# Attention unit order across PE, ACT and DVE, and a new pairing of gate and projection jobs and weight slabs

A Trainium2 kernel in raw Bass, reviewed for correctness before it was run.

## The reference

~~~python
import math
import jax, jax.numpy as jnp
from jax import lax
import numpy as np
D_MODEL = 1024
BATCH = 1
SEQ = 512
DEPTH = 2
DEC_BATCH = 8
DEC_SEQ = 16
PAST_LEN = 512
CHUNK = 64
WINDOW = 128
N_WIN_CHUNKS = WINDOW // CHUNK
HEAD_DIM = 64
HEADS_A = 8
KV_HEADS_A = 2
GROUP = HEADS_A // KV_HEADS_A
SWA_SCALE = HEAD_DIM ** -0.5
HEADS_B = 8
Q_LORA = 384
KV_LORA = 128
NOPE_DIM = 64
ROPE_DIM = 32
V_DIM = 64
MLA_SCALE = (NOPE_DIM + ROPE_DIM) ** -0.5
ROPE_THETA = 10000.0
Q_BLOCK = 128
IN_SPLITS = (HEADS_A * HEAD_DIM, KV_HEADS_A * HEAD_DIM, KV_HEADS_A * HEAD_DIM, Q_LORA, KV_LORA, ROPE_DIM)
IN_W = sum(IN_SPLITS)
NUM_BUCKETS = 32
MAX_DIST = 128
D_FF = 2816
CONV_W = 3
ALPHA = (2 * DEPTH) ** 0.25
BETA = (8 * DEPTH) ** -0.25
LN_EPS = 1e-5
RMS_EPS = 1e-6
kernel_name = 'hybrid_swa_mla_convglu_stream_step'
f32 = jnp.float32
def _layer_norm(x, g, b):
    xf = x.astype(f32)
    mu = jnp.mean(xf, -1, keepdims=True)
    var = jnp.mean(jnp.square(xf - mu), -1, keepdims=True)
    return ((xf - mu) * lax.rsqrt(var + LN_EPS) * g.astype(f32) + b.astype(f32)).astype(x.dtype)
def _rms_norm(x, g):
    xf = x.astype(f32)
    return (xf * lax.rsqrt(jnp.mean(xf * xf, -1, keepdims=True) + RMS_EPS) * g.astype(f32)).astype(x.dtype)
def _rope(x, pos):
    half = ROPE_DIM // 2
    inv = ROPE_THETA ** (-jnp.arange(half, dtype=f32) / half)
    ang = pos.astype(f32)[:, None] * inv[None, :]
    extra = x.ndim - 3
    cos = jnp.cos(ang).reshape(ang.shape[0], *([1] * extra), half)
    sin = jnp.sin(ang).reshape(ang.shape[0], *([1] * extra), half)
    x1 = x[..., :half].astype(f32)
    x2 = x[..., half:].astype(f32)
    return jnp.concatenate([x1 * cos - x2 * sin, x2 * cos + x1 * sin], -1).astype(x.dtype)
def _t5_bucket(rel):
    nb = NUM_BUCKETS // 2
    n = -rel
    ret = jnp.where(n < 0, nb, 0)
    n = jnp.abs(n)
    max_exact = nb // 2
    nf = jnp.maximum(n, 1).astype(f32)
    large = max_exact + (jnp.log(nf / max_exact) / math.log(MAX_DIST / max_exact) * (nb - max_exact)).astype(jnp.int32)
    large = jnp.minimum(large, nb - 1)
    return ret + jnp.where(n < max_exact, n, large)
def _t5_bias(rel, rel_bias):
    b = rel_bias[_t5_bucket(rel)]
    return jnp.moveaxis(b, -1, 0).reshape(KV_HEADS_A, GROUP, *rel.shape)
def _banded_sink_attention(q, kb, vb, bias, valid, sinks):
    s = jnp.einsum('bnqkgd,bnjkd->bnkgqj', q, kb).astype(f32) * SWA_SCALE + bias.astype(f32)
    if valid is not None:
        s = jnp.where(valid[None, :, None, None, None, :], s, -jnp.inf)
    sink = sinks.astype(f32).reshape(1, 1, KV_HEADS_A, GROUP, 1, 1)
    m = jnp.maximum(jnp.max(s, -1, keepdims=True), sink)
    p = jnp.exp(s - m)
    p = p / (jnp.sum(p, -1, keepdims=True) + jnp.exp(sink - m))
    return jnp.einsum('bnkgqj,bnjkd->bnqkgd', p.astype(vb.dtype), vb)
def _swa_prompt(qa, ka, va, sinks, rel_bias):
    B, S = qa.shape[:2]
    nc = S // CHUNK
    q = qa.reshape(B, nc, CHUNK, KV_HEADS_A, GROUP, HEAD_DIM)
    def band(t):
        tc = t.reshape(B, nc, CHUNK, KV_HEADS_A, HEAD_DIM)
        tp = jnp.pad(tc, ((0, 0), (N_WIN_CHUNKS, 0), (0, 0), (0, 0), (0, 0)))
        return jnp.concatenate([tp[:, i:i + nc] for i in range(N_WIN_CHUNKS + 1)], axis=2)
    J = (N_WIN_CHUNKS + 1) * CHUNK
    j = jnp.arange(J)
    rel = (j - N_WIN_CHUNKS * CHUNK)[None, :] - jnp.arange(CHUNK)[:, None]
    valid = (jnp.arange(nc)[:, None] - N_WIN_CHUNKS + j[None, :] // CHUNK) >= 0
    o = _banded_sink_attention(q, band(ka), band(va), _t5_bias(rel, rel_bias), valid, sinks)
    return o.reshape(B, S, HEADS_A * HEAD_DIM)
def _swa_sample(qa, ka, va, cache_k, cache_v, sinks, rel_bias):
    B, T = qa.shape[:2]
    k_all = jnp.concatenate([cache_k.astype(ka.dtype), ka], 1)
    v_all = jnp.concatenate([cache_v.astype(va.dtype), va], 1)
    rel = (jnp.arange(WINDOW + T) - WINDOW)[None, :] - jnp.arange(T)[:, None]
    o = _banded_sink_attention(qa[:, None], k_all[:, None], v_all[:, None], _t5_bias(rel, rel_bias), None, sinks)
    return o.reshape(B, T, HEADS_A * HEAD_DIM), k_all[:, -WINDOW:], v_all[:, -WINDOW:]
def _latent_attend(q_lat, q_rope, ckv, krope, mask):
    s = (jnp.einsum('bqhr,bkr->bhqk', q_lat, ckv) + jnp.einsum('bqhe,bke->bhqk', q_rope, krope)).astype(f32) * MLA_SCALE
    if mask is not None:
        s = jnp.where(mask[None, None], s, -jnp.inf)
    p = jax.nn.softmax(s, axis=-1).astype(ckv.dtype)
    return jnp.einsum('bhqk,bkr->bqhr', p, ckv)
def _mla_prompt(q_lat, q_rope, ckv, krope):
    B, S = q_lat.shape[:2]
    nqb = S // Q_BLOCK
    key_chunk = jnp.arange(S) // CHUNK
    ql = q_lat.reshape(B, nqb, Q_BLOCK, HEADS_B, KV_LORA).transpose(1, 0, 2, 3, 4)
    qr = q_rope.reshape(B, nqb, Q_BLOCK, HEADS_B, ROPE_DIM).transpose(1, 0, 2, 3, 4)
    starts = jnp.arange(nqb) * Q_BLOCK
    def block(args):
        ql_b, qr_b, start = args
        q_chunk = (start + jnp.arange(Q_BLOCK)) // CHUNK
        return _latent_attend(ql_b, qr_b, ckv, krope, key_chunk[None, :] <= q_chunk[:, None])
    out = lax.map(block, (ql, qr, starts))
    return out.transpose(1, 0, 2, 3, 4).reshape(B, S, HEADS_B, KV_LORA)
def _conv_ffn(x, conv_hist, w_up, conv_w, conv_b, w_down):
    u = x @ w_up
    a, b = u[..., :D_FF], u[..., D_FF:]
    a_ext = jnp.concatenate([conv_hist.astype(a.dtype), a], axis=1)
    a_conv = lax.conv_general_dilated(a_ext, conv_w[:, None, :].astype(a.dtype), (1,), 'VALID',
                                      dimension_numbers=('NWC', 'WIO', 'NWC'),
                                      feature_group_count=D_FF) + conv_b
    h = jax.nn.gelu(a_conv, approximate=False) * b
    return h @ w_down, a_ext[:, -(CONV_W - 1):]
def _layer(x, pos, cache, rel_bias, w_in, attn_sinks, q_norm, w_uq, kv_norm, w_uk, w_uv,
           w_proj_a, w_proj_b, w_gate, b_gate, w_out, ln1_g, ln1_b,
           w_up, conv_w, conv_b, w_down, ln2_g, ln2_b):
    B, T, _ = x.shape
    z = x @ w_in
    parts = []
    off = 0
    for w in IN_SPLITS:
        parts.append(z[..., off:off + w])
        off += w
    qa, ka, va, cq, ckv, kr = parts
    qa = qa.reshape(B, T, KV_HEADS_A, GROUP, HEAD_DIM)
    ka = ka.reshape(B, T, KV_HEADS_A, HEAD_DIM)
    va = va.reshape(B, T, KV_HEADS_A, HEAD_DIM)
    q = jnp.einsum('btr,rhe->bthe', _rms_norm(cq, q_norm), w_uq)
    q_rope = _rope(q[..., NOPE_DIM:], pos)
    q_lat = jnp.einsum('bthn,rhn->bthr', q[..., :NOPE_DIM], w_uk)
    ckv = _rms_norm(ckv, kv_norm)
    kr = _rope(kr, pos)
    if cache is None:
        y_a = _swa_prompt(qa, ka, va, attn_sinks, rel_bias)
        win_k, win_v = ka[:, -WINDOW:], va[:, -WINDOW:]
        o_lat = _mla_prompt(q_lat, q_rope, ckv, kr)
        conv_hist = jnp.zeros((B, CONV_W - 1, D_FF), x.dtype)
    else:
        c_k, c_v, c_ckv, c_kr, c_conv = cache
        y_a, win_k, win_v = _swa_sample(qa, ka, va, c_k, c_v, attn_sinks, rel_bias)
        o_lat = _latent_attend(q_lat, q_rope,
                               jnp.concatenate([c_ckv.astype(ckv.dtype), ckv], 1),
                               jnp.concatenate([c_kr.astype(kr.dtype), kr], 1), None)
        conv_hist = c_conv
    y_b = jnp.einsum('bthr,rhv->bthv', o_lat, w_uv).reshape(B, T, HEADS_B * V_DIM)
    g = jax.nn.sigmoid(x @ w_gate + b_gate)
    h = g[..., :D_MODEL] * (y_a @ w_proj_a) + g[..., D_MODEL:] * (y_b @ w_proj_b)
    x = _layer_norm(ALPHA * x + h @ w_out, ln1_g, ln1_b)
    f, conv_state = _conv_ffn(x, conv_hist, w_up, conv_w, conv_b, w_down)
    x = _layer_norm(ALPHA * x + f, ln2_g, ln2_b)
    return x, (win_k, win_v, ckv, kr, conv_state)
def setup_inputs(seed: int = 0) -> dict:
    key = jax.random.key(seed)
    ks = iter(jax.random.split(key, 32))
    def nrm(shape, scale):
        return jax.random.normal(next(ks), shape, f32) * scale
    L = DEPTH
    return {
        'x_prompt': nrm((BATCH, SEQ, D_MODEL), 1.0),
        'x_sample': nrm((DEC_BATCH, DEC_SEQ, D_MODEL), 1.0),
        'cache_swa_k': nrm((L, DEC_BATCH, WINDOW, KV_HEADS_A, HEAD_DIM), 1.0),
        'cache_swa_v': nrm((L, DEC_BATCH, WINDOW, KV_HEADS_A, HEAD_DIM), 1.0),
        'cache_mla_ckv': nrm((L, DEC_BATCH, PAST_LEN, KV_LORA), 1.0),
        'cache_mla_krope': nrm((L, DEC_BATCH, PAST_LEN, ROPE_DIM), 1.0),
        'state_conv': nrm((L, DEC_BATCH, CONV_W - 1, D_FF), 1.0),
        'rel_bias': nrm((NUM_BUCKETS, HEADS_A), 0.5),
        'w_in': nrm((L, D_MODEL, IN_W), D_MODEL ** -0.5),
        'attn_sinks': nrm((L, HEADS_A), 1.0),
        'q_norm': 1.0 + nrm((L, Q_LORA), 0.02),
        'w_uq': nrm((L, Q_LORA, HEADS_B, NOPE_DIM + ROPE_DIM), Q_LORA ** -0.5),
        'kv_norm': 1.0 + nrm((L, KV_LORA), 0.02),
        'w_uk': nrm((L, KV_LORA, HEADS_B, NOPE_DIM), KV_LORA ** -0.5),
        'w_uv': nrm((L, KV_LORA, HEADS_B, V_DIM), KV_LORA ** -0.5),
        'w_proj_a': nrm((L, HEADS_A * HEAD_DIM, D_MODEL), (HEADS_A * HEAD_DIM) ** -0.5),
        'w_proj_b': nrm((L, HEADS_B * V_DIM, D_MODEL), (HEADS_B * V_DIM) ** -0.5),
        'w_gate': nrm((L, D_MODEL, 2 * D_MODEL), D_MODEL ** -0.5),
        'b_gate': nrm((L, 2 * D_MODEL), 0.02),
        'w_out': nrm((L, D_MODEL, D_MODEL), D_MODEL ** -0.5 * BETA),
        'ln1_g': 1.0 + nrm((L, D_MODEL), 0.02),
        'ln1_b': nrm((L, D_MODEL), 0.02),
        'w_up': nrm((L, D_MODEL, 2 * D_FF), D_MODEL ** -0.5),
        'conv_w': nrm((L, CONV_W, D_FF), CONV_W ** -0.5),
        'conv_b': nrm((L, D_FF), 0.02),
        'w_down': nrm((L, D_FF, D_MODEL), D_FF ** -0.5 * BETA),
        'ln2_g': 1.0 + nrm((L, D_MODEL), 0.02),
        'ln2_b': nrm((L, D_MODEL), 0.02),
    }
def reference(x_prompt, x_sample, cache_swa_k, cache_swa_v, cache_mla_ckv, cache_mla_krope, state_conv,
              rel_bias, w_in, attn_sinks, q_norm, w_uq, kv_norm, w_uk, w_uv, w_proj_a, w_proj_b,
              w_gate, b_gate, w_out, ln1_g, ln1_b, w_up, conv_w, conv_b, w_down, ln2_g, ln2_b):
    pos_p = jnp.arange(x_prompt.shape[1], dtype=jnp.int32)
    pos_s = PAST_LEN + jnp.arange(x_sample.shape[1], dtype=jnp.int32)
    xp, xs = x_prompt, x_sample
    states_p, states_s = [], []
    for l in range(DEPTH):
        wl = (rel_bias, w_in[l], attn_sinks[l], q_norm[l], w_uq[l], kv_norm[l], w_uk[l], w_uv[l],
              w_proj_a[l], w_proj_b[l], w_gate[l], b_gate[l], w_out[l], ln1_g[l], ln1_b[l],
              w_up[l], conv_w[l], conv_b[l], w_down[l], ln2_g[l], ln2_b[l])
        xp, st_p = _layer(xp, pos_p, None, *wl)
        cache_l = (cache_swa_k[l], cache_swa_v[l], cache_mla_ckv[l], cache_mla_krope[l], state_conv[l])
        xs, st_s = _layer(xs, pos_s, cache_l, *wl)
        states_p.append(st_p)
        states_s.append(st_s)
    p_swa_k, p_swa_v, p_mla_ckv, p_mla_krope, p_conv = [jnp.stack(s) for s in zip(*states_p)]
    s_swa_k, s_swa_v, s_mla_ckv, s_mla_krope, s_conv = [jnp.stack(s) for s in zip(*states_s)]
    return (xp, xs, p_swa_k, p_swa_v, p_mla_ckv, p_mla_krope, p_conv,
            s_swa_k, s_swa_v, s_mla_ckv, s_mla_krope, s_conv)
_drawn_inputs = setup_inputs
def setup_inputs(seed=0):
    import zlib
    import numpy as np
    out = dict(_drawn_inputs(seed))
    spreads = {}
    factors = {'cache_mla_ckv': 2.826,
     'cache_mla_krope': 5.388,
     'rel_bias': 3.221,
     'attn_sinks': 8.0,
     'q_norm': 8.0,
     'kv_norm': 2.977,
     'b_gate': 8.0,
     'conv_b': 8.0}
    for name, (base, spread) in spreads.items():
        noise = np.random.default_rng([zlib.crc32(name.encode()), seed]).standard_normal(out[name].shape)
        drawn = base * np.exp(spread * noise) if base else spread * noise
        out[name] = __import__('jax').numpy.asarray(drawn.astype(out[name].dtype))
    for name, factor in factors.items():
        out[name] = (out[name] * factor).astype(out[name].dtype)
    return out
~~~

## The kernel before

This version passed the check below.

Parts that the change does not touch are left out, as marked.

~~~python
from contextlib import ExitStack
import numpy as np
import concourse.bass as bass
from concourse import mybir
F32 = mybir.dt.float32
F32R = mybir.dt.float32r
ALU = mybir.AluOpType
ACT = mybir.ActivationFunctionType
AX = mybir.AxisListType.X
P = 128
DEPTH, D, SEQ, NREQ, TDEC, PAST, CHUNK, WINDOW = 2, 1024, 512, 8, 16, 512, 64, 128
TS = NREQ * TDEC
T = SEQ + TS
HT = T // 2
KD = D // P
HEADS, GROUPS, HD = 8, 2, 64
GH = HEADS // GROUPS
QL, KVL, ROPE, NOPE, VD = 384, 128, 32, 64, 64
KQ = QL // P
DFF, CW = 2816, 3
NF = DFF // P
F1, F2 = 12, 10
BUCKETS = 32
ALPHA = (2 * DEPTH) ** 0.25
SWA_SCALE = HD ** -0.5
MLA_SCALE = (NOPE + ROPE) ** -0.5
LN_EPS, RMS_EPS = 1e-5, 1e-6
NEG = -(2.0 ** 100)
NB = SEQ // P
WB = WINDOW + P
SKEYS = WINDOW + TDEC
BKEYS = PAST + TDEC
REL = 2 * P + WINDOW
PITCH = HEADS * REL
Z_W = [2048, 2048, 1024, 2048, 2048, 2048]
UQ_W = [1536, 1536]
GP_W = [2048, 1024]
SLAB_W = (Z_W + UQ_W + GP_W * KD + [2048] * 4 + [2048] * F1 + [F1 * P] * KD + [2048] * F2 + [F2 * P] * KD)
NS = len(SLAB_W)
S_Z, S_UQ = 0, 6
S_GP = S_UQ + 2
S_OUT = S_GP + 2 * KD
S_UP1 = S_OUT + 4
S_DN1 = S_UP1 + F1
S_UP2 = S_DN1 + KD
S_DN2 = S_UP2 + F2
assert NS == S_DN2 + KD and NS % 2 == 0
J_CQ, J_CKV, J_KR, J_QA0, J_SCQ, J_SCKV, J_QA2, J_KA, J_VA = 0, 3, 4, 5, 7, 8, 9, 11, 12
J_NOPE, J_ROPE, J_LAT, J_TOK = 13, 17, 21, 29
J_UV = 33
J_GP = J_UV + 4
J_OUT = J_GP + 4 * KD
J_LN1 = J_OUT + KD
J_UP1 = J_LN1 + 2
J_DN1 = J_UP1 + 2 * F1
# ... lines 56 to 58 left out
NJ = J_LN2 + 2
JC = 3
LAST_JOB = ([1, 3, 4, 6, 10, 12, J_NOPE + 3, J_ROPE + 3] + [J_GP + 2 * k + 1 for k in range(2 * KD)]
# ... lines 62 to 64 left out
V_CW, V_CB, V_BG = 0, CW * NF, (CW + 1) * NF
V_G1 = V_BG + 2 * KD
V_B1, V_G2, V_B2 = V_G1 + KD, V_G1 + 2 * KD, V_G1 + 3 * KD
V_QN = V_G1 + 4 * KD
V_KVN = V_QN + KQ
NV = V_KVN + 1
UNITS = [("Ap", i, g) for i in range(NB) for g in range(GROUPS)] + [("As", r, 0) for r in range(NREQ)]
# ... lines 72 to 76 left out
NU = len(UNITS)
BS_UNIT = [u for u, x in enumerate(UNITS) if x[0] == "Bs"]
AS_LAST = max(u for u, x in enumerate(UNITS) if x[0] == "As")
def build(nc, inp, out):
    ctx = ExitStack()
    with ctx:
        def sb(name, shape, dt=F32):
            return ctx.enter_context(nc.sbuf_tensor(name, shape, dt))
# ... lines 85 to 108 left out
        def place(name, at, shape, dt=F32):
            size = int(np.prod(shape[1:]))
            used[0] = max(used[0], at + size)
            with ExitStack() as s:
                if at:
                    s.enter_context(nc.sbuf_tensor("below_" + name, [P, at], F32))
                return s.enter_context(nc.sbuf_tensor(name, shape, dt))
        TK = 5 * P
# ... lines 117 to 179 left out
        EXT = 2 + SEQ + NREQ * (TDEC + 2)
        NC_ = EXT - 2
# ... lines 182 to 190 left out
        ctx.enter_context(nc.sbuf_tensor("arena", [P, used[0]], F32))
        ps = ctx.enter_context(nc.psum_tensor("ps", [P, 8, 512], F32))
        def sem(name):
            return ctx.enter_context(nc.semaphore(name))
# ... lines 195 to 224 left out
        N_STORE = 7
        N_PAR = 10
        table_dram = nc.dram_tensor("bias_table", (P * (PITCH + 1),), F32).ap()
        def halves(ap):
            return ap.rearrange("p (a n) -> p a n", a=2)
        def pair(n, parts=slice(0, P)):
            k = 2 * (n % 4)
            return ps[parts, k:k + 2, 0:HT]
# ... lines 233 to 263 left out
        def _(sp):
# ... lines 265 to 278 left out
            with sp.Fori(0, DEPTH) as layer:
                def load_slab(s, slab=None, first=None):
                    sp.wait_ge(raw_free, layer * NS + (s if slab is None else slab) + 1)
                    settle(sp)
                    w = SLAB_W[s]
# ... lines 284 to 295 left out
                settle(sp)
                sp.dma_start(vec[:], at("vec").rearrange("a p n -> p (a n)")).then_inc(par_loaded, 16)
                sp.dma_start(cos_t[:], inp["cos"]).then_inc(par_loaded, 16)
                sp.dma_start(sin_t[:], inp["sin"]).then_inc(par_loaded, 16)
# ... lines 300 to 306 left out
                for s in range(2, S_GP):
                    load_slab(s)
                sp.wait_ge(job_taken, layer * NJ + J_LAT + 2)
                settle(sp)
                sp.dma_start(kc_t[:], at("kc_t").rearrange("a p r n -> p (a r) n")).then_inc(par_loaded, 16)
# ... lines 312 to 317 left out
                load_slab(S_GP + 1)
                sp.wait_ge(job_taken, layer * NJ + J_VA + 2)
                settle(sp)
                sp.wait_ge(ckv_ready, layer + 1)
# ... lines 322 to 326 left out
                sp.dma_start(out["v"][bass.ds(layer, 1)].rearrange("a p n -> p (a n)"), v_t[:, SEQ - WINDOW:]
                             ).then_inc(stored, 16)
                sp.dma_start(out["ckv"][bass.ds(layer, 1)].rearrange("a p n -> p (a n)"), ckv_t[:]).then_inc(stored, 16)
                sp.dma_start(out["kr"][bass.ds(layer, 1)].rearrange("a p n -> p (a n)"), kr_r[0:ROPE, :]
                             ).then_inc(stored, 16)
# ... lines 332 to 353 left out
                settle(sp)
                sp.dma_start(out["tail"][bass.ds(layer, 1)].rearrange("a p f n -> p (a f) n"), tail[:]).then_inc(stored, 16)
            sp.wait_ge(y_ready, KD)
            sp.dma_start(out["y_t"], res[:]).then_inc(stored, 16)
            sp.wait_ge(stored, 16 * (DEPTH * N_STORE + 1))
        @block.gpsimd
        def _(pool):
            pool.sem_inc(raw_free, 2)
            with pool.Fori(0, DEPTH) as layer:
                def low(s, slab):
                    w = SLAB_W[s]
                    pool.wait_ge(whi_ready, layer * NS + slab + 1)
                    pool.tensor_tensor(w_lo[:, s % 2, 0:w], w_raw[:, s % 2, 0:w],
                                       w_hi[:, s % 2, 0:w].bitcast(F32), ALU.subtract).then_inc(wlo_ready, 1)
                    pool.wait_ge(wlo_ready, layer * NS + slab + 1)
                    pool.sem_inc(raw_free, 1)
                def low_loop(s0, n):
# ... lines 371 to 382 left out
        def _(act):
            A = act.activation
            act.wait_ge(init_loaded, 96)
            for k in range(KD):
                A(x_hi[:, k, :], x_in[:, k, :], ACT.Copy).then_inc(x_hi_ready, 1)
            with act.Fori(0, DEPTH) as layer:
                def high(s, i=0, per=0, jper=0):
                    w = SLAB_W[s]
                    slab = s + i * per
                    act.wait_ge(raw_loaded[s % 2], layer * (NS * 8) + 8 * (slab - s % 2) + 16)
                    if s < 2:
                        act.wait_ge(job_done, layer * NJ + (JC - 2))
                    else:
                        act.wait_ge(job_done, layer * NJ + (JC + LAST_JOB[s - 2] + 1) + i * jper)
                    A(w_hi[:, s % 2, 0:w], w_raw[:, s % 2, 0:w], ACT.Copy).then_inc(whi_ready, 1)
                def job(n):
                    act.wait_ge(job_done, layer * NJ + JC + n + 1)
                def taken(n):
                    act.wait_ge(job_taken, layer * NJ + n + 2)
                high(0)
                high(1)
# ... lines 404 to 411 left out
                for k, (n, width) in enumerate(((J_SCQ, QL), (J_SCKV, KVL))):
                    job(n)
                    A(halves(rms[:, k, :]), pair(n), ACT.Sqrt, bias=RMS_EPS, scale=1.0 / width).then_inc(rms_std, 1)
                for k in range(KQ):
                    act.wait_ge(cq_scaled, layer * KQ + k + 1)
                    A(cq_hi[:, k, :], cqz[:, k, :], ACT.Copy).then_inc(cq_hi_ready, 1)
                for s in range(5, S_GP + 2):
                    high(s)
                def exps(u):
                    kind, i, g = UNITS[u]
                    b = u % 2
# ... lines 423 to 429 left out
                    elif kind == "As":
                        pr = probs[:, b, 0:SKEYS]
                        A(pr, pr, ACT.Exp, bias=st_nm[:, b, 0:1], accum_out=st_sum[:, b, 0:1])
                        A(st_es[:, b, 0:1], st_d[:, b, 0:1], ACT.Exp).then_inc(exp_ready, 1)
                    else:
                        if u >= 2:
                            act.wait_ge(turned, layer * NU + u - 1)
                        if kind == "Bp":
                            n = (i + 1) * P
                            for k in range(2):
                                ins = A(probs[:, b, k * 512:k * 512 + n], ps[:, 2 * b + k, 0:n], ACT.Exp,
                                        bias=st_nm[:, b, k:k + 1], scale=MLA_SCALE, accum_out=st_sum[:, b, k:k + 1])
                        else:
                            ins = A(probs[:, b, 0:BKEYS], flat(2 * b, BKEYS), ACT.Exp, bias=st_nm[:, b, 0:1],
                                    scale=MLA_SCALE, accum_out=st_sum[:, b, 0:1])
                        ins.then_inc(exp_ready, 1)
                def turned_half(u):
                    kind, i, g = UNITS[u]
                    b = u % 2
                    act.wait_ge(turned, layer * NU + u + 1)
                    if u >= 2:
                        act.wait_ge(out_done, layer * NU + u - 1)
                    A(*turned_copy(u, 0), ACT.Copy).then_inc(turned_act, 1)
                exps(0)
                for u in range(NU):
                    if u + 1 < NU:
                        exps(u + 1)
                    turned_half(u)
                act.wait_ge(out_taken, layer * NU + AS_LAST + 1)
                for k in range(4):
                    if k == 0:
                        act.wait_ge(out_taken, layer * NU + NU)
                    A(ya_hi[:, k, :], y_a[:, k, :], ACT.Copy).then_inc(ya_hi_ready, 1)
                for k in range(4):
                    job(J_UV + k)
                    A(halves(yb_hi[:, k, :]), pair(J_UV + k), ACT.Copy).then_inc(yb_hi_ready, 1)
                def mix(j, ahead):
                    act.wait_ge(job_taken, layer * NJ + J_GP + 4 * j + 1)
                    act.wait_ge(job_done, layer * NJ + JC + J_GP + 4 * j + 1)
                    A(halves(gate_a[:]), pair(J_GP), ACT.Sigmoid, bias=vec[:, bass.ds(V_BG + j, 1)]
                      ).then_inc(gates_ready, 1)
                    act.wait_ge(job_done, layer * NJ + JC + J_GP + 4 * j + 2)
                    A(halves(gate_b[:]), pair(J_GP + 1), ACT.Sigmoid, bias=vec[:, bass.ds(V_BG + KD + j, 1)]
                      ).then_inc(gates_ready, 1)
                    ahead(0)
                    act.wait_ge(mixed, layer * KD + j + 1)
                    A(row(h_hi, j), mix_a[:], ACT.Copy).then_inc(h_hi_ready, 1)
                    ahead(1)
                with act.Fori(0, KD - 1) as j:
                    mix(j, lambda k: high(S_GP + 2 + k, j, 2, 4))
                mix(KD - 1, lambda k: high(S_OUT + k))
                def norm(which, job0, v_beta):
                    for k in range(KD):
                        n = (layer * 2 + which) * KD + k
                        act.wait_ge(centred, n + 1)
                        act.wait_ge(ln_sq_used, n + 1)
                        A(sq[:, k % 2, :], res[:, k, :], ACT.Square).then_inc(ln_sq, 1)
                    act.wait_ge(job_done, layer * NJ + JC + job0 + 2)
                    A(halves(std[:]), pair(job0 + 1), ACT.Sqrt, bias=LN_EPS, scale=1.0 / D).then_inc(ln_std, 1)
                    for k in range(KD):
                        n = (layer * 2 + which) * KD + k
                        act.wait_ge(ln_scaled, n + 1)
                        A(x_hi[:, k, :], res[:, k, :], ACT.Identity, bias=vec[:, v_beta + k:v_beta + k + 1]
                          ).then_inc(xn_hi, 1)
                high(S_OUT + 2)
                high(S_OUT + 3)
                high(S_UP1)
                high(S_UP1 + 1)
                norm(0, J_LN1, V_B1)
                def feed(j, k, jj, job0, n_first, ahead):
                    act.wait_ge(job_done, layer * NJ + JC + n_first + 2 * jj + 1)
                    act.wait_ge(conv_ready, layer * NF + j + 1)
                    a = pair(job0)
# ... lines 503 to 537 left out
        def _(dve):
# ... lines 539 to 546 left out
            TT, TSC, STT = dve.tensor_tensor, dve.tensor_scalar, dve.scalar_tensor_tensor
# ... lines 548 to 551 left out
            for k in range(KD):
                dve.wait_ge(x_hi_ready, k + 1)
                TT(x_lo[:, k, :], x_in[:, k, :], x_hi[:, k, :].bitcast(F32), ALU.subtract).then_inc(x_lo_ready, 1)
            dve.wait_ge(table_done, 1)
            dve.tensor_copy(tab_sb[:], ps[:, :, 0:REL]).then_inc(bias_tab, 1)
            with dve.Fori(0, DEPTH) as layer:
                restart()
                def job(n):
                    dve.wait_ge(job_done, layer * NJ + JC + n + 1)
                def take(n, to, src=None):
                    job(n)
                    dve.tensor_copy(to, pair(n) if src is None else src).then_inc(job_taken, 1)
                dve.wait_ge(bias_loaded, layer * 16 + 16 * (HEADS + 1))
                dve.memset(bias_p[0:CHUNK, :, WB - CHUNK:], NEG).then_inc(bias_masked, 1)
                dve.memset(bias_p[CHUNK:, :, 0:CHUNK], NEG).then_inc(bias_masked, 1)
                dve.wait_ge(par_loaded, layer * (16 * N_PAR) + 16 * (N_PAR - 2))
                TSC(nsink_p[:], sink_p[:], -1.0, None, ALU.mult).then_inc(sinks_ready, 1)
                TSC(nsink_s[:], sink_s[:], -1.0, None, ALU.mult).then_inc(sinks_ready, 1)
                for k in range(KQ):
                    take(J_CQ + k, halves(cqz[:, k, :]))
# ... lines 572 to 574 left out
                TT(halves(kr_t[:, 1, :]), pair(J_KR, slice(32, 64)), halves(sin_t[32:64, :]), ALU.mult
                   ).then_inc(job_taken, 1)
                dve.wait_ge(job_taken, layer * NJ + J_KR + 2)
                for q in range(4):
                    ins = TT(kr_r[32 * q:32 * q + 32, :], kr_t[:, 0, :], kr_t[:, 1, :], ALU.add)
# ... lines 580 to 601 left out
                for k in range(KQ):
                    dve.wait_ge(cq_hi_ready, layer * KQ + k + 1)
                    TT(cq_lo[:, k, :], cqz[:, k, :], cq_hi[:, k, :].bitcast(F32), ALU.subtract).then_inc(cq_lo_ready, 1)
                dve.wait_ge(cq_lo_ready, layer * KQ + KQ)
                for t in range(2):
# ... lines 607 to 611 left out
                for k in range(2):
                    job(J_ROPE + 2 * k)
                    TT(halves(cqz[:, 0, :]), pair(J_ROPE + 2 * k), halves(cos_t[:]), ALU.mult).then_inc(job_taken, 1)
                    job(J_ROPE + 2 * k + 1)
                    TT(halves(cqz[:, 1, :]), pair(J_ROPE + 2 * k + 1), halves(sin_t[:]), ALU.mult).then_inc(job_taken, 1)
                    dve.wait_ge(job_taken, layer * NJ + J_ROPE + 2 * k + 3)
                    link(TT(q_r[:, k, :], cqz[:, 0, :], cqz[:, 1, :], ALU.add))
                    for q in range(4):
# ... lines 620 to 628 left out
                take(J_TOK + 3, ckv_new[:].rearrange("p a n -> p (a n)"),
                     flat(2 * ((J_TOK + 3) % 4), 1024, slice(0, TDEC)))
                def peaks(u):
                    kind, i, g = UNITS[u]
                    b = u % 2
# ... lines 634 to 636 left out
                    if kind == "Ap":
# ... lines 638 to 642 left out
                        link(STT(st_nm[:, b, :], st_mx[:, b, :], -1.0, nsink_p[:, g * GH:(g + 1) * GH], ALU.mult, ALU.min))
                        TT(st_d[:, b, :], st_nm[:, b, :], sink_p[:, g * GH:(g + 1) * GH], ALU.add).then_inc(peak_ready, 1)
                    elif kind == "As":
                        pr = probs[:, b, 0:SKEYS]
                        link(STT(pr, ps[:, 2 * b, 0:SKEYS], SWA_SCALE, bias_s[:], ALU.mult, ALU.add))
                        link(dve.tensor_reduce(st_mx[:, b, 0:1], pr, AX, ALU.max))
                        link(STT(st_nm[:, b, 0:1], st_mx[:, b, 0:1], -1.0, nsink_s[:], ALU.mult, ALU.min))
                        TT(st_d[:, b, 0:1], st_nm[:, b, 0:1], sink_s[:], ALU.add).then_inc(peak_ready, 1)
                    else:
                        if kind == "Bp":
                            m = 2
                            link(dve.tensor_reduce(st_mx[:, b, 0:2], ps[:, 2 * b:2 * b + 2, 0:(i + 1) * P], AX, ALU.max))
                        else:
                            m = 1
                            link(dve.tensor_reduce(st_mx[:, b, 0:1], flat(2 * b, BKEYS), AX, ALU.max))
                        TSC(st_nm[:, b, 0:m], st_mx[:, b, 0:m], -MLA_SCALE, None, ALU.mult).then_inc(peak_ready, 1)
                def normalise(u):
                    kind, i, g = UNITS[u]
# ... lines 661 to 671 left out
                def turned_half(u):
# ... lines 673 to 675 left out
                    dve.tensor_copy(*turned_copy(u, 1)).then_inc(turned_dve, 1)
                def take_out(u):
                    kind, i, g = UNITS[u]
                    o = ps[:, 6 + u % 2, :]
                    dve.wait_ge(out_done, layer * NU + u + 1)
                    if kind == "Ap":
                        gp = slice(g * HD, (g + 1) * HD)
                        to, src = y_a[gp, :, i * P:(i + 1) * P], o[gp, :].rearrange("p (t q) -> p t q", t=GH)
                    elif kind == "As":
                        s0 = SEQ + i * TDEC
                        to, src = y_a[:, :, s0:s0 + TDEC], o[:, 0:GH * TDEC].rearrange("p (t q) -> p t q", t=GH)
                    elif kind == "Bp":
                        to = q_lat[:, 2 * g:2 * g + 2, i * P:(i + 1) * P]
                        src = o[:, 0:2 * P].rearrange("p (h q) -> p h q", h=2)
                    else:
                        to, src = q_lat[:, i, SEQ:], o[:, 0:P]
                    dve.tensor_copy(to, src).then_inc(out_taken, 1)
                dve.wait_ge(sinks_ready, layer * 2 + 2)
                dve.wait_ge(bias_masked, layer * 2 + 2)
                peaks(0)
                normalise(0)
                for u in range(NU):
                    if u + 1 < NU:
                        peaks(u + 1)
                    turned_half(u)
                    if u + 1 < NU:
                        normalise(u + 1)
                    if u >= 1:
                        take_out(u - 1)
                take_out(NU - 1)
                for k in range(4):
                    dve.wait_ge(ya_hi_ready, layer * 4 + k + 1)
                    TT(ya_lo[:, k, :], y_a[:, k, :], ya_hi[:, k, :].bitcast(F32), ALU.subtract).then_inc(ya_lo_ready, 1)
                for k in range(4):
                    dve.wait_ge(yb_hi_ready, layer * 4 + k + 1)
                    TT(halves(yb_lo[:, k, :]), pair(J_UV + k), halves(yb_hi[:, k, :].bitcast(F32)), ALU.subtract
                       ).then_inc(job_taken, 1)
                settle(dve)
                with dve.Fori(0, KD) as j:
                    dve.wait_ge(gates_ready, (layer * KD + j) * 2 + 2)
                    dve.sem_inc(job_taken, 2)
                    dve.wait_ge(job_done, layer * NJ + JC + J_GP + 4 * j + 3)
                    TT(halves(mix_a[:]), pair(J_GP + 2), halves(gate_a[:]), ALU.mult).then_inc(job_taken, 1)
                    dve.wait_ge(job_done, layer * NJ + JC + J_GP + 4 * j + 4)
                    TT(halves(mix_b[:]), pair(J_GP + 3), halves(gate_b[:]), ALU.mult).then_inc(job_taken, 1)
                    dve.wait_ge(job_taken, layer * NJ + J_GP + 4 * j + 5)
                    TT(mix_a[:], mix_a[:], mix_b[:], ALU.add).then_inc(mixed, 1)
                    dve.wait_ge(h_hi_ready, layer * KD + j + 1)
                    TT(row(h_lo, j), mix_a[:], row(h_hi, j).bitcast(F32), ALU.subtract).then_inc(h_lo_ready, 1)
                    dve.wait_ge(h_lo_ready, layer * KD + j + 1)
                def residual(n, k, j, n_loop):
                    dve.wait_ge(job_done, layer * NJ + JC + n_loop + j + 1)
                    r = row(res, j)
                    STT(halves(r), halves(row(x_hi, j).bitcast(F32)), ALPHA, pair(n + k), ALU.mult, ALU.add
                        ).then_inc(job_taken, 1)
                    dve.wait_ge(job_taken, layer * NJ + n_loop + j + 2)
                    STT(r, row(x_lo, j).bitcast(F32), ALPHA, r, ALU.mult, ALU.add).then_inc(res_ready, 1)
                def norm(which, job0, v_gain, v_beta):
                    job(job0)
                    for k in range(KD):
                        STT(halves(res[:, k, :]), pair(job0), -1.0 / D, halves(res[:, k, :]), ALU.mult, ALU.add
                            ).then_inc(centred, 1)
                    dve.wait_ge(centred, (layer * 2 + which) * KD + KD)
                    dve.sem_inc(job_taken, 1)
                    dve.wait_ge(ln_std, layer * 2 + which + 1)
                    link(dve.reciprocal(std[:], std[:]))
                    dve.sem_inc(job_taken, 1)
                    for k in range(KD):
                        STT(res[:, k, :], res[:, k, :], vec[:, v_gain + k:v_gain + k + 1], std[:], ALU.mult, ALU.mult
# ... lines 745 to 757 left out
                def feed(j, jj, job0, n_first):
# ... lines 759 to 763 left out
                    STT(f_conv[:, 0:NC_], f_ext[:, 0:EXT - 2], w(0), f_conv[:, 0:NC_], ALU.mult, ALU.add
                        ).then_inc(conv_ready, 1)
                    dve.wait_ge(job_done, layer * NJ + JC + n_first + 2 * jj + 2)
                    dve.wait_ge(gelu_ready, layer * NF + j + 1)
                    up = pair(job0 + 1)
# ... lines 769 to 775 left out
                    dve.wait_ge(fh_hi_ready, layer * NF + j + 1)
                    TT(row(hf_lo, jj), f_h[:], row(hf_hi, jj).bitcast(F32), ALU.subtract).then_inc(fh_lo_ready, 1)
                    dve.wait_ge(fh_lo_ready, layer * NF + j + 1)
                def feed_half(f0, nf, job0):
# ... lines 780 to 792 left out
                with dve.Fori(0, 2) as i:
                    for k in range(4):
                        j = i * 4 + k
                        dve.wait_ge(job_done, layer * NJ + JC + J_DN2 + j + 1)
                        TT(halves(row(res, j)), pair(J_DN2 + k), halves(row(res, j)), ALU.add).then_inc(job_taken, 1)
                restart()
                norm(1, J_LN2, V_G2, V_B2)
# ... lines 800 to 803 left out
            for k in range(KD):
                TT(res[:, k, :], x_hi[:, k, :].bitcast(F32), x_lo[:, k, :].bitcast(F32), ALU.add).then_inc(y_ready, 1)
        @block.tensor
        def _(pe):
            MM = pe.matmul
# ... lines 809 to 816 left out
            with pe.Fori(0, DEPTH) as layer:
                def start_job(n, first, i=0, per=0):
                    if n >= 4:
                        pe.wait_ge(job_taken, layer * NJ + (n - 3 + 1) + i * per)
                    else:
                        pe.wait_ge(job_taken, layer * NJ + 1)
                def dense(n, s, tile0, tiles, hi, lo, k0=0, m=P, i=0, jper=0, sper=0, last=False, first=False):
                    start_job(n, False, i, jper)
                    if first:
# ... lines 826 to 828 left out
                    for t in range(tiles):
# ... lines 830 to 832 left out
                        for x, w in ((hi, wh), (lo, wh), (hi, wl)):
                            for a in range(2):
                                ins = MM(out_[:, a, :], w, x[:, k, a * HT:(a + 1) * HT],
                                         start=t == 0 and w is wh and x is hi, stop=t == tiles - 1 and w is wl)
                    ins.then_inc(job_done, 1)
                def full(n, lhs, rhs, first=True, last=True, out_=None):
                    out_ = pair(n) if out_ is None else out_
                    for a in range(2):
                        ins = MM(out_[:, a, :], lhs, rhs[:, a * HT:(a + 1) * HT], start=first, stop=last)
                    return ins
                def z(n, s, tile0, m=P, first=False, last=False):
                    dense(n, s, tile0, KD, x_hi, x_lo, m=m, first=first, last=last)
                z(0, 0, 0, first=True)
# ... lines 846 to 851 left out
                for n, tiles in ((J_SCQ, range(KQ)), (J_SCKV, [KQ])):
                    start_job(n, False)
                    pe.wait_ge(sq_ready, layer * (KQ + 1) + tiles[-1] + 1)
                    for k in tiles:
                        ins = full(n, ones[:], cq_sq[:, k, :], k == tiles[0], k == tiles[-1])
                    ins.then_inc(job_done, 1)
                z(9, 4, 0, first=True)
                z(10, 4, KD, last=True)
# ... lines 860 to 867 left out
                for h in range(HEADS):
                    n = J_LAT + h
                    start_job(n, False)
                    if h % 2 == 0:
                        pe.wait_ge(job_taken, layer * NJ + J_NOPE + h // 2 + 2)
                    full(n, ukp[:, h, :], q_nope[:, h // 2, :]).then_inc(job_done, 1)
                pe.wait_ge(ckv_ready, layer + 1)
                for k, src in ((0, v_t), (2, ckv_t)):
                    start_job(J_TOK + k, False)
                    bank = 2 * ((J_TOK + k) % 4)
                    for b in range(NB):
                        ins = pe.transpose(ps[:, bank, b * P:(b + 1) * P], src[:, b * P:(b + 1) * P], ident[:])
                    ins.then_inc(job_done, 1)
                    start_job(J_TOK + k + 1, False)
                    bank = 2 * ((J_TOK + k + 1) % 4)
                    for r in range(NREQ):
                        c = SEQ + r * TDEC
                        ins = pe.transpose(ps[0:TDEC, bank + r // 4, (r % 4) * P:(r % 4 + 1) * P],
                                           src[:, c:c + TDEC], ident[:])
                    ins.then_inc(job_done, 1)
                def scores(u):
                    kind, i, g = UNITS[u]
                    b = u % 2
# ... lines 891 to 926 left out
                def turn(u):
# ... lines 928 to 951 left out
                    ins.then_inc(turned, 1)
                def values(u):
                    kind, i, g = UNITS[u]
                    b = u % 2
# ... lines 956 to 970 left out
                            MM(o[gp, 0:HD], vc[:, i, gp], pt[:, gp], start=True, stop=False)
                            ins = MM(o[gp, 0:HD], v_new[:, i, gp], pt[0:TDEC, P + gg * HD:P + (gg + 1) * HD],
                                     start=False, stop=True)
                    elif kind == "Bp":
                        for k in range(i + 1):
                            ins = MM(o[:, 0:2 * P], ckv_tok[:, k, :], pt[:, k * 256:(k + 1) * 256],
                                     start=k == 0, stop=k == i)
                    else:
                        for k in range(PAST // P):
                            MM(o[:, 0:P], ckvc[:, i % 2, k * P:(k + 1) * P], pt[:, k * P:(k + 1) * P],
                               start=k == 0, stop=False)
                        ins = MM(o[:, 0:P], ckv_new[:, i, :], pt[0:TDEC, PAST:PAST + P], start=False, stop=True)
                    ins.then_inc(out_done, 1)
                pe.wait_ge(job_taken, layer * NJ + J_UV + 1)
                pe.wait_ge(kr_ready, layer + 1)
                pe.wait_ge(qr_ready, layer * 2 + 2)
                pe.wait_ge(par_loaded, layer * (16 * N_PAR) + 16 * N_PAR)
                scores(0)
                for u in range(NU):
                    if u + 1 < NU:
                        scores(u + 1)
                    turn(u)
                    if u >= 1:
                        values(u - 1)
                values(NU - 1)
                pe.wait_ge(out_taken, layer * NU + NU)
                for k in range(4):
                    n = J_UV + k
                    start_job(n, False)
                    for hh in range(2):
                        h = 2 * k + hh
                        hp = slice(hh * VD, (hh + 1) * VD)
                        to, lhs = pair(n, hp), uv[:, h * VD:(h + 1) * VD]
                        MM(to[:, 0, :], lhs, q_lat[:, h, 0:HT], start=True, stop=True)
                        MM(to[:, 1, 0:SEQ - HT], lhs, q_lat[:, h, HT:SEQ], start=True, stop=True)
                        ins = MM(to[:, 1, SEQ - HT:].rearrange("p (r n) -> p r n", r=NREQ), lhs,
                                 q_lat[:, :, SEQ + h * TDEC:SEQ + (h + 1) * TDEC], start=True, stop=True)
                    ins.then_inc(job_done, 1)
                pe.wait_ge(ya_lo_ready, layer * 4 + 4)
                pe.wait_ge(job_taken, layer * NJ + J_GP + 1)
                settle(pe)
                with pe.Fori(0, KD) as j:
                    g = dict(i=j, jper=4, sper=2)
                    dense(J_GP, S_GP, 0, KD, x_hi, x_lo, first=True, **g)
                    dense(J_GP + 1, S_GP, KD, KD, x_hi, x_lo, last=True, **g)
                    dense(J_GP + 2, S_GP + 1, 0, 4, ya_hi, ya_lo, first=True, **g)
                    dense(J_GP + 3, S_GP + 1, 4, 4, yb_hi, yb_lo, last=True, **g)
                pe.wait_ge(h_lo_ready, layer * KD + KD)
                settle(pe)
                with pe.Fori(0, 2) as i:
                    for k in range(4):
                        dense(J_OUT + k, S_OUT + k // 2, (k % 2) * KD, KD, h_hi, h_lo, first=k % 2 == 0,
                              last=k % 2 == 1, i=i, jper=4, sper=2)
                def norm(which, job0):
                    base = layer * 2 + which
                    start_job(job0, False)
                    pe.wait_ge(res_ready, layer * (2 * KD) + res_count[which])
                    for k in range(KD):
                        ins = full(job0, ones[:], res[:, k, :], k == 0, k == KD - 1)
                    ins.then_inc(job_done, 1)
                    start_job(job0 + 1, False)
                    for k in range(KD):
                        pe.wait_ge(ln_sq, base * KD + k + 1)
                        full(job0 + 1, ones[:], sq[:, k % 2, :], k == 0, k == KD - 1).then_inc(ln_sq_used, 1)
                    pe.wait_ge(ln_sq_used, base * KD + KD + 2)
                    pe.sem_inc(job_done, 1)
                res_count = {0: KD, 1: 2 * KD}
                norm(0, J_LN1)
# ... lines 1039 to 1056 left out
                down_half(S_DN2, J_DN2, F2)
                pe.wait_ge(job_taken, layer * NJ + J_LN2 + 1)
                norm(1, J_LN2)
                pe.wait_ge(xn_lo, layer * (2 * KD) + 2 * KD)
def tiles_of(w, cols):
    w = w[:, cols]
    return w.reshape(w.shape[0] // P, P, w.shape[1]).transpose(1, 0, 2).reshape(P, -1)
def slabs_of(w_in, w_uq, w_gate, w_proj_a, w_proj_b, w_out, w_up, w_down):
# ... lines 1065 to 1069 left out
    cq = [c0 + k * P + ar(P) for k in range(KQ)]
    ckv = c0 + QL + ar(P)
    kr = c0 + QL + KVL + ar(ROPE)
    swap = np.concatenate([ar(ROPE // 2, ROPE), ar(ROPE // 2)])
    krs = np.concatenate([kr, kr[swap]] * 2)
    out = []
    def slab(*parts):
        x = np.concatenate(parts, 1)
        out.append(np.concatenate([x, np.zeros((P, 2048 - x.shape[1]), x.dtype)], 1))
    for jobs in ((cq[0], cq[1]), (cq[2], ckv), (krs,), (q_a[0], q_a[1]), (q_a[2], q_a[3]), (ka, va)):
        slab(*[tiles_of(w_in, c) for c in jobs])
    nope, rope = w_uq[:, :, :NOPE], w_uq[:, :, NOPE:]
    slab(*[tiles_of(nope[:, 2 * k:2 * k + 2].reshape(QL, P), ar(P)) for k in range(4)])
    slab(*[tiles_of(rope[:, 4 * k:4 * k + 4][:, :, e].reshape(QL, P), ar(P))
           for k in range(2) for e in (ar(ROPE), swap)])
    pa = w_proj_a[np.concatenate(q_a)]
    for j in range(KD):
        c = j * P + ar(P)
        slab(tiles_of(w_gate, c), tiles_of(w_gate, D + c))
        slab(tiles_of(pa, c), tiles_of(w_proj_b, c))
    for j in range(0, KD, 2):
        slab(tiles_of(w_out, j * P + ar(P)), tiles_of(w_out, (j + 1) * P + ar(P)))
    for f0, f1 in ((0, F1), (F1, NF)):
        for j in range(f0, f1):
            slab(tiles_of(w_up, j * P + ar(P)), tiles_of(w_up, DFF + j * P + ar(P)))
        for j in range(KD):
            slab(tiles_of(w_down[f0 * P:f1 * P], j * P + ar(P)))
    return np.stack(out)
def rows_of(v):
    return v.reshape(-1, P).T
def constants():
    f = np.float32
    pos = np.concatenate([np.arange(SEQ), np.tile(PAST + np.arange(TDEC), NREQ)]).astype(f)
    half = ROPE // 2
    inv = (f(10000.0) ** (-np.arange(half, dtype=f) / f(half))).astype(f)
    ang = pos[None, :] * inv[:, None]
    cos, sin = np.cos(ang).astype(f), np.sin(ang).astype(f)
    rel = np.arange(REL) - (P - 1) - WINDOW
# ... lines 1108 to 1117 left out
    return {
        "cos": np.tile(np.concatenate([cos, cos]), (4, 1)), "sin": np.tile(np.concatenate([-sin, sin]), (4, 1)),
        "hot": hot, "mask_q": mask_q, "ident": np.eye(P, dtype=f), "ones": np.ones((P, P), f),
    }
OUTS = {
# ... lines 1123 to 1126 left out
def kernel(x_prompt, x_sample, cache_swa_k, cache_swa_v, cache_mla_ckv, cache_mla_krope, state_conv,
# ... lines 1128 to 1132 left out
    L = range(DEPTH)
# ... lines 1134 to 1159 left out
    inp = {k[3:]: nc.dram_tensor(k, v.shape, mybir.dt.from_np(v.dtype), kind="ExternalInput").ap()
           for k, v in arrays.items()}
    out = {k: nc.dram_tensor("out_" + k, v, F32, kind="ExternalOutput").ap() for k, v in OUTS.items()}
# ... lines 1163 to 1179 left out
~~~

## The change

The change runs attention two units ahead: scores, peaks and exps of unit u+2 are issued around the turn and values of unit u, so each unit's output matmul and evacuation come sooner. It also pairs each gate half with its own projection in one 1536-column slab, which evens out the slab loads. The first gate matmul can then start before all of `y_b` has been split. ACT prepares the next weight slabs as soon as each pair of jobs is done, and DVE multiplies each gated branch as soon as its gate is ready.

~~~diff
--- before.py
+++ after.py
@@ -33,9 +33,9 @@
 REL = 2 * P + WINDOW
 PITCH = HEADS * REL
 Z_W = [2048, 2048, 1024, 2048, 2048, 2048]
 UQ_W = [1536, 1536]
-GP_W = [2048, 1024]
+GP_W = [(KD + KD // 2) * P] * 2
 SLAB_W = (Z_W + UQ_W + GP_W * KD + [2048] * 4 + [2048] * F1 + [F1 * P] * KD + [2048] * F2 + [F2 * P] * KD)
 NS = len(SLAB_W)
 S_Z, S_UQ = 0, 6
 S_GP = S_UQ + 2
@@ -450,12 +450,13 @@
                     if u >= 2:
                         act.wait_ge(out_done, layer * NU + u - 1)
                     A(*turned_copy(u, 0), ACT.Copy).then_inc(turned_act, 1)
                 exps(0)
+                exps(1)
                 for u in range(NU):
-                    if u + 1 < NU:
-                        exps(u + 1)
                     turned_half(u)
+                    if u + 2 < NU:
+                        exps(u + 2)
                 act.wait_ge(out_taken, layer * NU + AS_LAST + 1)
                 for k in range(4):
                     if k == 0:
                         act.wait_ge(out_taken, layer * NU + NU)
@@ -467,15 +468,15 @@
                     act.wait_ge(job_taken, layer * NJ + J_GP + 4 * j + 1)
                     act.wait_ge(job_done, layer * NJ + JC + J_GP + 4 * j + 1)
                     A(halves(gate_a[:]), pair(J_GP), ACT.Sigmoid, bias=vec[:, bass.ds(V_BG + j, 1)]
                       ).then_inc(gates_ready, 1)
-                    act.wait_ge(job_done, layer * NJ + JC + J_GP + 4 * j + 2)
-                    A(halves(gate_b[:]), pair(J_GP + 1), ACT.Sigmoid, bias=vec[:, bass.ds(V_BG + KD + j, 1)]
+                    ahead(0)
+                    act.wait_ge(job_done, layer * NJ + JC + J_GP + 4 * j + 3)
+                    A(halves(gate_b[:]), pair(J_GP + 2), ACT.Sigmoid, bias=vec[:, bass.ds(V_BG + KD + j, 1)]
                       ).then_inc(gates_ready, 1)
-                    ahead(0)
+                    ahead(1)
                     act.wait_ge(mixed, layer * KD + j + 1)
                     A(row(h_hi, j), mix_a[:], ACT.Copy).then_inc(h_hi_ready, 1)
-                    ahead(1)
                 with act.Fori(0, KD - 1) as j:
                     mix(j, lambda k: high(S_GP + 2 + k, j, 2, 4))
                 mix(KD - 1, lambda k: high(S_OUT + k))
                 def norm(which, job0, v_beta):
@@ -692,18 +693,17 @@
                     dve.tensor_copy(to, src).then_inc(out_taken, 1)
                 dve.wait_ge(sinks_ready, layer * 2 + 2)
                 dve.wait_ge(bias_masked, layer * 2 + 2)
                 peaks(0)
+                peaks(1)
                 normalise(0)
                 for u in range(NU):
-                    if u + 1 < NU:
-                        peaks(u + 1)
                     turned_half(u)
                     if u + 1 < NU:
                         normalise(u + 1)
-                    if u >= 1:
-                        take_out(u - 1)
-                take_out(NU - 1)
+                    if u + 2 < NU:
+                        peaks(u + 2)
+                    take_out(u)
                 for k in range(4):
                     dve.wait_ge(ya_hi_ready, layer * 4 + k + 1)
                     TT(ya_lo[:, k, :], y_a[:, k, :], ya_hi[:, k, :].bitcast(F32), ALU.subtract).then_inc(ya_lo_ready, 1)
                 for k in range(4):
@@ -711,12 +711,14 @@
                     TT(halves(yb_lo[:, k, :]), pair(J_UV + k), halves(yb_hi[:, k, :].bitcast(F32)), ALU.subtract
                        ).then_inc(job_taken, 1)
                 settle(dve)
                 with dve.Fori(0, KD) as j:
+                    dve.wait_ge(gates_ready, (layer * KD + j) * 2 + 1)
+                    dve.sem_inc(job_taken, 1)
+                    dve.wait_ge(job_done, layer * NJ + JC + J_GP + 4 * j + 2)
+                    TT(halves(mix_a[:]), pair(J_GP + 1), halves(gate_a[:]), ALU.mult).then_inc(job_taken, 1)
                     dve.wait_ge(gates_ready, (layer * KD + j) * 2 + 2)
-                    dve.sem_inc(job_taken, 2)
-                    dve.wait_ge(job_done, layer * NJ + JC + J_GP + 4 * j + 3)
-                    TT(halves(mix_a[:]), pair(J_GP + 2), halves(gate_a[:]), ALU.mult).then_inc(job_taken, 1)
+                    dve.sem_inc(job_taken, 1)
                     dve.wait_ge(job_done, layer * NJ + JC + J_GP + 4 * j + 4)
                     TT(halves(mix_b[:]), pair(J_GP + 3), halves(gate_b[:]), ALU.mult).then_inc(job_taken, 1)
                     dve.wait_ge(job_taken, layer * NJ + J_GP + 4 * j + 5)
                     TT(mix_a[:], mix_a[:], mix_b[:], ALU.add).then_inc(mixed, 1)
@@ -985,15 +987,14 @@
                 pe.wait_ge(kr_ready, layer + 1)
                 pe.wait_ge(qr_ready, layer * 2 + 2)
                 pe.wait_ge(par_loaded, layer * (16 * N_PAR) + 16 * N_PAR)
                 scores(0)
+                scores(1)
                 for u in range(NU):
-                    if u + 1 < NU:
-                        scores(u + 1)
                     turn(u)
-                    if u >= 1:
-                        values(u - 1)
-                values(NU - 1)
+                    if u + 2 < NU:
+                        scores(u + 2)
+                    values(u)
                 pe.wait_ge(out_taken, layer * NU + NU)
                 for k in range(4):
                     n = J_UV + k
                     start_job(n, False)
@@ -1005,17 +1006,17 @@
                         MM(to[:, 1, 0:SEQ - HT], lhs, q_lat[:, h, HT:SEQ], start=True, stop=True)
                         ins = MM(to[:, 1, SEQ - HT:].rearrange("p (r n) -> p r n", r=NREQ), lhs,
                                  q_lat[:, :, SEQ + h * TDEC:SEQ + (h + 1) * TDEC], start=True, stop=True)
                     ins.then_inc(job_done, 1)
-                pe.wait_ge(ya_lo_ready, layer * 4 + 4)
-                pe.wait_ge(job_taken, layer * NJ + J_GP + 1)
                 settle(pe)
                 with pe.Fori(0, KD) as j:
                     g = dict(i=j, jper=4, sper=2)
                     dense(J_GP, S_GP, 0, KD, x_hi, x_lo, first=True, **g)
-                    dense(J_GP + 1, S_GP, KD, KD, x_hi, x_lo, last=True, **g)
-                    dense(J_GP + 2, S_GP + 1, 0, 4, ya_hi, ya_lo, first=True, **g)
-                    dense(J_GP + 3, S_GP + 1, 4, 4, yb_hi, yb_lo, last=True, **g)
+                    pe.wait_ge(ya_lo_ready, layer * 4 + 4)
+                    dense(J_GP + 1, S_GP, KD, 4, ya_hi, ya_lo, **g)
+                    dense(J_GP + 2, S_GP + 1, 0, KD, x_hi, x_lo, first=True, **g)
+                    pe.wait_ge(job_taken, layer * NJ + J_GP + 1)
+                    dense(J_GP + 3, S_GP + 1, KD, 4, yb_hi, yb_lo, **g)
                 pe.wait_ge(h_lo_ready, layer * KD + KD)
                 settle(pe)
                 with pe.Fori(0, 2) as i:
                     for k in range(4):
@@ -1084,10 +1085,10 @@
            for k in range(2) for e in (ar(ROPE), swap)])
     pa = w_proj_a[np.concatenate(q_a)]
     for j in range(KD):
         c = j * P + ar(P)
-        slab(tiles_of(w_gate, c), tiles_of(w_gate, D + c))
-        slab(tiles_of(pa, c), tiles_of(w_proj_b, c))
+        slab(tiles_of(w_gate, c), tiles_of(pa, c))
+        slab(tiles_of(w_gate, D + c), tiles_of(w_proj_b, c))
     for j in range(0, KD, 2):
         slab(tiles_of(w_out, j * P + ar(P)), tiles_of(w_out, (j + 1) * P + ar(P)))
     for f0, f1 in ((0, F1), (F1, NF)):
         for j in range(f0, f1):
~~~

## The check

The check is the build for the chip, then a run in the instruction-level simulator with its race detector on. The run must end, and the outputs must be finite and agree with the reference within bounds. The ways it can end:

A. it passes
B. a data race: two accesses to the same memory (SBUF, PSUM or DRAM) that nothing orders, a PSUM bank conflict among them
C. a semaphore race: a wait that different increments can meet, or an increment or clear that is not ordered with a wait and can change what the wait sees
D. deadlock or hang: instructions wait on each other for ever, whether the build finds the cycle, the simulator stops, or the run times out
E. NaN or inf turns up in an output or on the way
F. wrong values: finite, but they differ from the reference by more than the check allows
G. a read of memory that was never written or still holds another tile's data, or an access out of bounds
H. the build refuses the kernel: no space, an operand or instruction that the hardware rules do not allow, or a check of the builder such as low-precision accumulation
I. the chip stops the program with an error

## The review, before the run

**Attention order.** Old PE order was s0 s1 t0 s2 t1 v0 s3; the new order is s0 s1 t0 s2 v0 t1 s3. In both, `scores(u+2)` follows `turn(u)` and precedes `values(u)`, so score banks and prefetched caches keep their distance. ACT's order is unchanged: e0 e1 h0 e2 h1.

DVE becomes p0 p1 n0 h0 n1 p2 o0 h1. No cycle appears. `take_out(0)` needs v0, which needs both h0 copies, which need only t0.

The value bank `6 + u % 2` is safe even if the unshown part of `values` has no wait on `out_taken`. `take_out(u-2)` precedes DVE's `turned_half(u)`, on which `values(u)` depends. The `st_*` halves are safe because `peaks(u+2)` follows `normalise(u)`, which needs `exps(u)`. All NU calls of `values` and `take_out` remain.

**Slabs.** Each GP slab is 8+4 tiles, 1536 columns, and `slab` pads to 2048. Weight offsets 0 and KD match the two `tiles_of` parts. `LAST_JOB` still gives J_GP+1 and J_GP+3 as the last users, and `high` waits on those. `last=` is dropped on two `dense` calls. The visible end of `dense` only increments `job_done`, and weight reuse is ordered by that semaphore, so this looks harmless.

**Start of the GP loop.** `start_job(J_GP)` needs J_UV taken, so its PSUM pair is free. `ya_lo_ready` is awaited before J_GP+1. `job_taken >= J_GP+1` is awaited before J_GP+3 reads `yb`. ACT's own `job_taken` wait at the head of `mix` protects `gate_a` and `gate_b` from the previous trip.

**`mix_a` and `h_hi`.** DVE waits on `h_hi_ready` before the next trip overwrites `mix_a`. `gates_ready` is 2 per trip, and the waits at +1 and +2 match.

**`job_taken` in the GP loop.** This deserves the least trust. Let B = layer\*NJ + J_GP + 4j; the trip starts at B+1. DVE's increments are:
- a: `dve.sem_inc(job_taken, 1)`, for GP.
- b: completion of `TT(halves(mix_a[:]), pair(J_GP + 1), ...)`, for GP+1.
- c: the second `dve.sem_inc(job_taken, 1)`, for GP+2.
- d: completion of the `mix_b` product, for GP+3.

Between b and c stands only `dve.wait_ge(gates_ready, ... + 2)`. ACT raises that after `job_done` of J_GP+2. PE's J_GP+2 needs only `job_taken >= B`, so nothing on that path depends on the `mix_a` product. A `sem_inc` is a sequencer action. The Trainium skill's PSUM page says such an increment waits for dispatch of earlier work, not its completion. So c may land before b.

PE's next-trip `start_job(J_GP + 1)` waits for J_GP+1-2+4(j+1) = B+3. Both {a, b} and {a, c} give B+3. In the second case PE overwrites `pair(J_GP + 1)` while DVE may still read it.

No earlier PE wait closes this. Next-trip J_GP needs B+2, which a alone gives, and its slab wait comes from ACT's `ahead(0)`, which needs only job GP+1 done. The other thresholds are sound: B+4 needs a, b and c, since d follows both b and c, and B+5 needs all four.

The old loop did `sem_inc(job_taken, 2)` before either product, so no such choice existed. Elsewhere the code waits for its own completion before a `sem_inc`: `pool.wait_ge(wlo_ready, ...)`, `dve.wait_ge(centred, ...)`, `pe.wait_ge(ln_sq_used, ...)`. Here that wait is missing.

In ordinary timing 48 matmuls and a sigmoid separate b from c, so the values should come out right. A detector that looks at order rather than timing should object to the wait. It passes only if `sem_inc` counts as ordered behind earlier DVE completions.

**Numerics.** The products and sums are unchanged.

Chances: A 25%, B 8%, C 58%, D 4%, E 0.5%, F 2%, G 1%, H 1%, I 0.5%.

Forecast: C

## The result

The version failed with a semaphore race.

~~~text
SemaphoreRace: PE (I-5776) waits for semaphore $106 job_taken >= 40, which can be met by DVE (I-3134) (incremented it to 40) and also by DVE (I-3134) (incremented it to 40), DVE (I-3138) (incremented it to 41), DVE (I-3142) (incremented it to 42): on hardware the wait may pass after either.
~~~

## The repair

A later version passed the same check. Against the failing version:

~~~diff
--- before.py
+++ after.py
@@ -710,18 +710,19 @@
                     dve.wait_ge(yb_hi_ready, layer * 4 + k + 1)
                     TT(halves(yb_lo[:, k, :]), pair(J_UV + k), halves(yb_hi[:, k, :].bitcast(F32)), ALU.subtract
                        ).then_inc(job_taken, 1)
                 settle(dve)
                 with dve.Fori(0, KD) as j:
                     dve.wait_ge(gates_ready, (layer * KD + j) * 2 + 1)
                     dve.sem_inc(job_taken, 1)
                     dve.wait_ge(job_done, layer * NJ + JC + J_GP + 4 * j + 2)
                     TT(halves(mix_a[:]), pair(J_GP + 1), halves(gate_a[:]), ALU.mult).then_inc(job_taken, 1)
+                    dve.wait_ge(job_taken, layer * NJ + J_GP + 4 * j + 3)
                     dve.wait_ge(gates_ready, (layer * KD + j) * 2 + 2)
                     dve.sem_inc(job_taken, 1)
                     dve.wait_ge(job_done, layer * NJ + JC + J_GP + 4 * j + 4)
                     TT(halves(mix_b[:]), pair(J_GP + 3), halves(gate_b[:]), ALU.mult).then_inc(job_taken, 1)
                     dve.wait_ge(job_taken, layer * NJ + J_GP + 4 * j + 5)
                     TT(mix_a[:], mix_a[:], mix_b[:], ALU.add).then_inc(mixed, 1)
                     dve.wait_ge(h_hi_ready, layer * KD + j + 1)
                     TT(row(h_lo, j), mix_a[:], row(h_hi, j).bitcast(F32), ALU.subtract).then_inc(h_lo_ready, 1)
                     dve.wait_ge(h_lo_ready, layer * KD + j + 1)
~~~

## Why

**The fault.** It lies in DVE's gate loop, where the old `dve.sem_inc(job_taken, 2)` was split and its second half moved behind a product:

`TT(halves(mix_a[:]), pair(J_GP + 1), halves(gate_a[:]), ALU.mult).then_inc(job_taken, 1)`
`dve.wait_ge(gates_ready, (layer * KD + j) * 2 + 2)`
`dve.sem_inc(job_taken, 1)`

The product raises `job_taken` when it completes. The `sem_inc` after it waits only for `gates_ready`. ACT raises that after reading `pair(J_GP + 2)`, and nothing on that path depends on the product.

The Trainium skill's PSUM page says that an increment carried by a sequencer instruction waits for earlier work to be dispatched, not completed. The `sem_inc` may therefore land before the product's own increment.

**The arithmetic.** `J_GP` is `J_UV + 4` = 37. Take n of job n leaves the semaphore at n + 2, so once J_UV + 3 = 36 is taken the loop starts at 38 in layer 0. On trip 0 the four increments, in code order, are:
- 39: the first `sem_inc`, for J_GP.
- 40: the `mix_a` product, for J_GP + 1.
- 41: the second `sem_inc`, for J_GP + 2.
- 42: the `mix_b` product, for J_GP + 3.

In PE's gate loop `start_job` waits for n − 2 + 4i. Of the four jobs only J_GP + 1 = 38 gives 40, at i = 1. That wait should mean that DVE has finished reading `pair(38)`, banks 4 and 5, which the job is about to overwrite. The first `sem_inc` plus the product make 40. The first `sem_inc` plus the second also make 40, with the product outstanding.

By their values, I-3134, I-3138 and I-3142 fit the `mix_a` product, the second `sem_inc` and the `mix_b` product. This mapping is inferred, since the message prints no source lines.

**Why the old loop passed.** Both bare increments came first, in one step. The two products followed as DVE instructions that increment on completion. PE's next J_GP + 2 waits for one more than the bare pair gives, so it needed the first product, and no semaphore held the second product behind it. That version passed, which suggests that the checker accepts two DVE completions as ordered. What is new is a sequencer increment after an unfinished product.

**The repair.** It is one line, before the second `gates_ready` wait:

`dve.wait_ge(job_taken, layer * NJ + J_GP + 4 * j + 3)`

On trip 0 of layer 0 this is 40. DVE has not yet issued its second `sem_inc`, so only the first `sem_inc` and the product can make 40. The second `sem_inc` then always follows the product's completion. This cures the fault: PE's wait for 40 again implies that the read of `pair(J_GP + 1)` is over. The same holds on every trip, because the threshold moves by 4 with j.

The rest of the change needed no repair and stands in the version that passed: the new order of scores, turns and values, the 1536-column slabs, ACT's moved `ahead` calls and the moved PE waits.

**Not settled.** The message's second list holds the product itself as well as the two later increments. How the checker builds that list is not shown, nor whether later trips would be reported too.

## On a chip

The code allows PE to overwrite banks 4 and 5 while DVE still reads them, which by the Trainium skill's PSUM page raises a collision error and can give wrong data. In ordinary timing it would probably not happen, because ACT's slab copy and second sigmoid, which start only after the job that the product waits for, come before the second `sem_inc`; no chip run is shown.

## The review in hindsight

The review was right, and it named the wait, the instructions and the value. The deciding step was to list the four increments of a trip by kind and then ask which subsets reach each PE threshold: "Both {a, b} and {a, c} give B+3." With B = 37 on the first trip that is the 40 in the message. It also followed ACT's path to c and found that "nothing on that path depends on the `mix_a` product."

Comparing the site with the code's own habit of waiting before a `sem_inc` pointed at the missing line, which is what the repair adds.

One step was left without support: B+4 was called sound "since d follows both b and c". No semaphore orders d behind b; only DVE's own order does. The earlier version, which relied on the same order for its two products and passed, would have backed the claim.

## What to carry to other kernels

When several increments of one semaphore come from one engine, separate those that fire on completion from bare `sem_inc` steps, which do not wait for earlier work to complete. For each wait, ask whether another subset of the increments reaches the same count without the one that matters. When a combined `sem_inc` is split and part of it moves behind an instruction that raises the same semaphore, first wait for that instruction's own count, as the repair does.
